# A change to a kernel

A Trainium2 kernel in raw Bass. Each change is traced through the code before it is run; then its result is given, and at the end why.

## The inputs

From the reference program:

~~~python
D_MODEL = 1024
BATCH = 1
SEQ = 256
DEPTH = 1
D_MIX = D_MODEL
N_MIXERS = 4
GROUP_W = D_MIX // N_MIXERS
HEAD_DIM = 64
N_HEADS_GROUP = GROUP_W // HEAD_DIM
QK_SCALE = HEAD_DIM ** -0.5
POOL_WINDOWS = (2, 4, 8, 16)
POOL_CH = GROUP_W // len(POOL_WINDOWS)
MAX_WINDOW = 16
RWKV_DECAY_LORA = 64
RWKV_A_LORA = 64
RWKV_GATE_LORA = 128
RWKV_COLS = 3 * GROUP_W + RWKV_DECAY_LORA + RWKV_A_LORA + RWKV_GATE_LORA
RWKV_GN_EPS = 64e-5
GLA_GATE_LORA = 16
GLA_GATE_TAU = 16.0
GLA_COLS = 4 * GROUP_W + GLA_GATE_LORA
CHUNK = 64
D_IN = GROUP_W + 4 * GROUP_W + RWKV_COLS + GLA_COLS
D_FF = 2816
NORM_EPS = 1e-6
GATE_FLOOR = 1e-30
DEPTH_2 = 2
GRID_W = 64
NA_HEADS = 16
NA_HEAD_DIM = D_MODEL // NA_HEADS
NA_WIN_H = 8
NA_WIN_W = 16
MLA_HEADS = 16
MLA_Q_LORA = D_MODEL // 4
MLA_KV_LORA = D_MODEL // 8
MLA_NOPE = 64
MLA_ROPE = 32
MLA_V = 64
ROPE_THETA = 10000.0
Q_BLOCK = 128
FFN_DIM = 2816
N_EXPERTS = 8
TOP_K = 2
EXPERT_DIM = 1792
_drawn_inputs = setup_inputs
def setup_inputs(seed=0):
    out = dict(first_inputs(seed))
    for name, value in second_inputs(seed + 1).items():
        if name != "x":
            out[name + "_2"] = value
    return out
def setup_inputs(seed=0):
    import zlib
    import numpy as np
    out = dict(_drawn_inputs(seed))
    spreads = {}
    factors = {'pool_b': 6.183,
     'rwkv_k_k': 3.78,
     'rwkv_ln_b': 8.0,
     'na_rpb_2': 4.934,
     'mla_q_norm_2': 8.0,
     'mla_kv_norm_2': 8.0,
     'final_norm_2': 5.563}
    for name, (base, spread) in spreads.items():
        noise = np.random.default_rng([zlib.crc32(name.encode()), seed]).standard_normal(out[name].shape)
        drawn = base * np.exp(spread * noise) if base else spread * noise
        out[name] = __import__('jax').numpy.asarray(drawn.astype(out[name].dtype))
    for name, factor in factors.items():
        out[name] = (out[name] * factor).astype(out[name].dtype)
    return out
~~~

## The kernel

This version passes the check below. Parts that the changes do not touch are left out, as marked.

~~~python
from contextlib import ExitStack
import numpy as np
import concourse.bass as bass
from concourse import mybir
F32 = mybir.dt.float32
F32R = mybir.dt.float32r
BF16 = mybir.dt.bfloat16
U32 = mybir.dt.uint32
ALU = mybir.AluOpType
ACT = mybir.ActivationFunctionType
AX_X = mybir.AxisListType.X
P = 128
T = 256
D = 1024
KT = D // P
NB = T // P
CW = 256
CHUNK = KT * CW
FFN_UNITS = 2816 // CW
EXPERTS = 8
EXPERT_UNITS = 1792 // CW
G = 256
GT = G // P
HD = 64
# ... lines 25 to 27 left out
MIX_TILES = 26
GLA_LORA = 16
ADA_W = 384
ADA_UNITS = 2 * 6 * D // ADA_W
MODS = 6 * KT
AH = 16
# ... lines 34 to 36 left out
QL, ROPE, QH = 256, 32, 96
# ... lines 38 to 40 left out
VECTORS = [
# ... lines 42 to 47 left out
NVEC = sum(n for _, n in VECTORS)
VEC = {}
for _name, _n in VECTORS:
    VEC[_name] = sum(VECTORS[i][1] for i in range(len(VEC)))
def shape_constants():
# ... lines 53 to 89 left out
    def pack(parts):
        at, where = 0, {}
# ... lines 92 to 96 left out
class Lane:
    def __init__(self, sem):
        self.sem, self.n, self.queue, self.seen = sem, 0, [], {}
    def mark(self):
        return (self.sem, self.n)
    def wait(self, *marks):
        for m in marks:
            if m is None:
                continue
            sem, value = m
            if value > 0 and self.seen.get(sem.name, 0) < value:
                self.seen[sem.name] = value
                self.queue.append(lambda e, s=sem, v=value: e.wait_ge(s, v))
    def step(self, make, *after):
        self.wait(*after)
        self.n += 1
        self.queue.append(lambda e: make(e).then_inc(self.sem, 1))
        return self.mark()
    def plain(self, make):
        self.queue.append(make)
    def loop(self, first, end, body):
        def run(e):
            with e.Fori(first, end) as i:
                body(e, i)
# ... lines 121 to 124 left out
def build_program(nc, a, out):
    (_, MAIN), (_, ATT) = shape_constants()
    stack = ExitStack()
    with stack:
        def sb(name, shape, dt=F32, ctx=stack):
            return ctx.enter_context(nc.sbuf_tensor("sb_" + name, shape, dt))
        def sem(name):
            return stack.enter_context(nc.semaphore(name))
        bank = [stack.enter_context(nc.psum_tensor(f"bank{i}", [P, 512], F32)) for i in range(8)]
        pe, act, dve, pool, sp = (Lane(sem("done_" + n)) for n in ("pe", "act", "dve", "pool", "sp"))
# ... lines 135 to 138 left out
        xn = sb("xn", [P, KT, T])
        xhi = sb("xhi", [P, KT, T], F32R)
        xlo = sb("xlo", [P, KT, T], F32R)
# ... lines 142 to 145 left out
        ada_raw = sb("ada_raw", [P, KT, ADA_W])
# ... lines 147 to 150 left out
        vec = sb("vec", [P, NVEC])
        rstd = sb("rstd", [P, 2, T])
        zero = sb("zero", [P, 512], BF16)
        def C(name, p0=0, p1=P):
            at, n = MAIN[name]
            return cst[p0:p1, at:at + n]
        def V(name, i=0, p0=0, p1=P):
            return vec[p0:p1, VEC[name] + i:VEC[name] + i + 1]
        ident, ones = C("ident"), C("ones")
        def dma(lane, dst, src, name, *after):
            s = sem("in_" + name)
            lane.wait(*after)
            lane.queue.append(lambda e: e.dma_start(dst, src).then_inc(s, 16))
            return (s, 16)
        def meet():
            marks = [l.mark() for l in (pe, act, dve, pool)]
            for l in (pe, act, dve, pool):
                l.wait(*marks)
            return marks
        got_x = dma(act, x[:, :, :], a["x"], "x")
        got_vec = dma(act, vec[:, :], a["vec"], "vec")
        got_cst = dma(act, cst[:, :], a["cst"], "cst")
        for l in (pe, act, dve, pool):
            l.wait(got_vec, got_cst)
        m_zero = pool.step(lambda e: e.memset(zero[:, :], 0.0))
        m_cact = act.step(lambda e: e.activation(cact[:, :], vec[:, VEC["c_2"]:VEC["c_2"] + KT], ACT.Silu), got_vec)
        dve.wait(m_cact)
        pe.wait(m_zero)
        s_raw = [sem(f"raw_landed{s}") for s in range(3)]
        s_hi = [sem(f"high_ready{s}") for s in range(3)]
        s_lo = [sem(f"low_ready{s}") for s in range(3)]
        s_used = [sem(f"weights_used{s}") for s in range(3)]
        uses = [0, 0, 0]
        for s in range(3):
            pe.plain(lambda e, s=s: e.sem_inc(s_used[s], 1))
            act.plain(lambda e, s=s: e.sem_inc(s_hi[s], 1))
            dve.plain(lambda e, s=s: e.sem_inc(s_lo[s], 1))
        def load(e, s, n, src):
            e.wait_ge(s_lo[s], n + 1)
            e.dma_start(raw[s][:, :], src).then_inc(s_raw[s], 16)
        def high(e, s, n):
            e.wait_ge(s_raw[s], 16 * n + 16)
            e.wait_ge(s_used[s], n + 1)
            e.activation(whi[s][:, :], raw[s][:, :], ACT.Copy).then_inc(s_hi[s], 1)
        def low(e, s, n):
            e.wait_ge(s_hi[s], n + 2)
            e.tensor_tensor(wlo[s][:, :], raw[s][:, :], whi[s][:, :], ALU.subtract).then_inc(s_lo[s], 1)
        def product(e, dst, w, x_parts, first, last, skip=False):
            (wh, wl), (xh, xl) = w, x_parts
            e.matmul(dst, wh, xh, start=first, stop=False, skip_group_check=skip)
            e.matmul(dst, wh, xl, start=False, stop=False, skip_group_check=skip)
            return e.matmul(dst, wl, xh, start=False, stop=last, skip_group_check=skip)
# ... lines 203 to 214 stand in the diff
        def inv_root(dst, src, scale, eps, *after):
# ... lines 216 to 239 stand in the diff
        for l, s in ((pe, s_adr), (dve, s_ada), (act, s_silu), (dve, s_mult), (dve, s_hlo)):
            l.plain(lambda e, s=s: e.sem_inc(s, 1))
# ... lines 242 to 260 stand in the diff
                e.wait_ge(s_used[C_], b0[C_] + j + 1)
                e.activation(hhi[:, :, :], h[:, :, :], ACT.Copy).then_inc(s_hhi, 1)
            def a_silu(e, j):
                e.wait_ge(s_used[A_], b0[A_] + j + 2)
                e.wait_ge(s_mult, u0 + j + 1)
                e.activation(sil[:, :, :], GATE[:, :], ACT.Silu).then_inc(s_silu, 1)
            def v_hlo(e, j):
                e.wait_ge(s_hhi, u0 + j + 1)
                e.tensor_tensor(hlo[:, :, :], h[:, :, :], hhi[:, :, :], ALU.subtract).then_inc(s_hlo, 1)
            def v_mult(e, j):
                e.wait_ge(s_used[B_], b0[B_] + j + 2)
                e.wait_ge(s_hlo, u0 + j + 1)
                e.wait_ge(s_silu, u0 + j + 2)
                if weight is None:
                    e.tensor_tensor(h[:, :, :], sil[:, :, :], UP[:, :], ALU.mult).then_inc(s_mult, 1)
                else:
                    e.tensor_tensor(h[:, :, :], sil[:, :, :], UP[:, :], ALU.mult).then_inc(s_ctmp, 1)
                    e.wait_ge(s_ctmp, j + 1)
                    e.tensor_tensor(h[:, :, :], h[:, :, :], weight(j), ALU.mult).then_inc(s_mult, 1)
            def v_ada(e, j):
                e.wait_ge(s_ada_raw, 16 * (ada_first + j) + 16)
                e.wait_ge(s_adr, ada_first + j + 1)
                c0 = (ada_first + j) * (KT - 1)
                e.tensor_scalar(ada_acc[:, :], ada_raw[:, 0, :], cact[:, 0:1], None, ALU.mult).then_inc(s_chain, 1)
                for k in range(1, KT):
                    e.wait_ge(s_chain, c0 + k)
                    e.scalar_tensor_tensor(ada_acc[:, :], ada_raw[:, k, :], cact[:, k:k + 1], ada_acc[:, :],
                                           ALU.mult, ALU.add).then_inc(s_ada if k == KT - 1 else s_chain, 1)
            def p_ada(e, j):
                e.wait_ge(s_ada, ada_first + j + 2)
                for i in range(ADA_W // P):
# ... lines 292 to 302 stand in the diff
            def p_down(e, j):
                e.wait_ge(s_lo[C_], b0[C_] + j + 2)
                e.wait_ge(s_hlo, u0 + j + 2)
                for m in range(KT):
                    for k in range(2):
                        l = product(e, bank[m // 2][:, (m % 2) * T:(m % 2 + 1) * T],
                                    wtile(C_, k * D + m * P), (hhi[:, k, :], hlo[:, k, :]),
# ... lines 310 to 316 stand in the diff
                a_silu(e, j)
                if more:
                    high(e, A_, b0[A_] + j + 1)
                    high(e, B_, b0[B_] + j + 1)
            def dve_body(e, j, more=True):
                v_hlo(e, j - 1)
                low(e, C_, b0[C_] + j - 1)
                if has_ada(j):
                    v_ada(e, j)
                if more:
                    low(e, A_, b0[A_] + j + 1)
                v_mult(e, j)
                if more:
                    low(e, B_, b0[B_] + j + 1)
            def pe_body(e, j):
                p_gate(e, j, A_, GATE, s_silu)
                p_gate(e, j, B_, UP, s_mult)
# ... lines 334 to 343 stand in the diff
                if j == 0:
                    act.plain(lambda e: a_silu(e, 0))
            act.loop(1, n - 1, act_body)
            act.plain(lambda e: act_body(e, n - 1, False))
            act.plain(lambda e: a_hhi(e, n - 1))
            act.plain(lambda e: high(e, C_, b0[C_] + n - 1))
            dve.plain(lambda e: low(e, A_, b0[A_]))
            dve.plain(lambda e: low(e, B_, b0[B_]))
            if has_ada(0):
                dve.plain(lambda e: v_ada(e, 0))
            dve.plain(lambda e: low(e, A_, b0[A_] + 1))
            dve.plain(lambda e: v_mult(e, 0))
            dve.plain(lambda e: low(e, B_, b0[B_] + 1))
            dve.loop(1, n - 1, dve_body)
# ... lines 358 to 368 stand in the diff
            pe.loop(1, n - 1, pe_body)
            pe.plain(lambda e: pe_body(e, n - 1))
            pe.plain(lambda e: p_down(e, n - 1))
            for b in range(4):
# ... lines 373 to 379 stand in the diff
                nth = uses[s]
                uses[s] += 1
                sp.plain(lambda e, s=s, nth=nth, c=c: load(e, s, nth, w[c]))
# ... lines 383 to 392 stand in the diff
                                            k == 0, k == KT - 1)
                            else:
                                o = dst[:, m * CW:(m + 1) * CW]
                                wh, wl = (z[s][:, k * CW:(k + 1) * CW] for z in (whi, wlo))
                                xh, xl = (z[:, k, m * P:(m + 1) * P] for z in (xhi, xlo))
                                l = product(e, o, (xh, xl), (wh, wl), k == 0, k == KT - 1)
                    l.then_inc(s_used[s], 1)
                pe.plain(run)
                done.append((s_used[s], nth + 2))
                if c >= 2:
                    marks.append(evac(c - 2, bank[4 + (c - 2) % 3], done[c - 2]))
            for c in range(max(n - 2, 0), n):
# ... lines 405 to 423 stand in the diff
                    if gate is None:
                        r = dve.step(lambda e, k=k, src=src: e.tensor_tensor(x[:, k, :], src, x[:, k, :], ALU.add), m)
                    else:
                        r = dve.step(lambda e, k=k, src=src: e.scalar_tensor_tensor(
                            x[:, k, :], src, gate(k), x[:, k, :], ALU.mult, ALU.add), m)
# ... lines 429 to 451 stand in the diff
            return mt
# ... lines 453 to 481 stand in the diff
                def run(e, lane=lane):
                    for item in lane.queue:
                        item(e)
                attach(run)
def token_mixer(env, m_in):
    a, sb, bank, pe, act, dve, pool = (env[n] for n in ("a", "sb", "bank", "pe", "act", "dve", "pool"))
    C, V, ident, ones, dma, meet = (env[n] for n in ("C", "V", "ident", "ones", "dma", "meet"))
    linear, square_sum, inv_root, rstd, y = (env[n] for n in ("linear", "square_sum", "inv_root", "rstd", "xn"))
    with ExitStack() as outer:
        meet()
        p = sb("p", [P, MIX_TILES, T], ctx=outer)
# ... lines 493 to 501 left out
        w_lora = [dma(act, lora[0:64, 0, :], a["rwkv_w2"], "rwkv_w2", m_z),
                  dma(act, lora[64:128, 1, :], a["rwkv_a2"], "rwkv_a2", m_z),
                  dma(act, g2[:, :], a["rwkv_g2"], "rwkv_g2"),
                  dma(act, gw2[:, :], a["gla_w2"], "gla_w2"),
                  dma(act, wga[:, :, :], a["w_in_ga"], "w_in_ga")]
        w_pool = [dma(act, wp[i % 2 * 64:i % 2 * 64 + 64, i // 2, i % 2 * 64:i % 2 * 64 + 64],
                      a["pool_w"][i], f"pool_w{i}", m_zp) for i in range(4)]
        def evac(c, b, m):
            dst = p[:, 2 * c:2 * c + 2, :]
            src = b[:, :].rearrange("p (k t) -> p k t", k=2)
# ... lines 512 to 521 stand in the diff
        for l in (pe, act, dve, pool):
            l.wait(*ready, *w_lora, *w_pool)
        def TT(lane, o, i0, i1, op, *after):
            return lane.step(lambda e: e.tensor_tensor(o, i0, i1, op), *after)
        def TS(lane, o, i0, s1, s2, op0, op1, *after):
            if op1 is None:
                return lane.step(lambda e: e.tensor_scalar(o, i0, s1, None, op0), *after)
            return lane.step(lambda e: e.tensor_scalar(o, i0, s1, s2, op0, op1), *after)
        def STT(o, i0, s, i1, op0, op1, *after):
            return dve.step(lambda e: e.scalar_tensor_tensor(o, i0, s, i1, op0, op1), *after)
        def AC(o, i, f, *after, bias=None, scale=None):
            kw = {}
            if bias is not None:
                kw["bias"] = bias
            if scale is not None:
                kw["scale"] = scale
            return act.step(lambda e: e.activation(o, i, f, **kw), *after)
        def MM(o, l, r, start, stop, *after):
            return pe.step(lambda e: e.matmul(o, l, r, start=start, stop=stop), *after)
        def to_tokens(src, dst, b, *after):
            for i in range(GT):
                for blk in range(NB):
                    o = bank[b][:, blk * T + i * P:blk * T + (i + 1) * P]
                    m = pe.step(lambda e, o=o, i=i, blk=blk: e.transpose(o, src[:, i, blk * P:(blk + 1) * P], ident),
                                *after)
# ... lines 547 to 573 left out
        def gated_attention(q, k, g, vt, dst, *after):
            with ExitStack() as c2:
# ... lines 576 to 589 left out
                for n, w in enumerate(levels):
                    e_, pair = ex[n % 2], n % 2
                    if w:
# ... lines 593 to 601 left out
                        wait = (m4, m5)
                    else:
                        kk_, qq_, wait = kf, qf, tuple(after)
                    for hh in range(MH):
                        hp, ti = hh % 2 * HD, hh // 2 * T
                        bk = bank[2 * pair + hh % 2]
                        if w < P:
                            for blk in range(NB):
                                o = bk[:, (hh // 2) * T + blk * P:(hh // 2) * T + (blk + 1) * P]
                                mm = MM(o, kk_[hp:hp + HD, ti + blk * P:ti + (blk + 1) * P],
                                        qq_[hp:hp + HD, ti + blk * P:ti + (blk + 1) * P], True, True,
                                        *wait, m_cp[pair])
                        else:
                            o = bk[:, (hh // 2) * P:(hh // 2 + 1) * P]
                            mm = MM(o, kk_[hp:hp + HD, ti:ti + P], qq_[hp:hp + HD, ti + P:ti + 2 * P],
                                    True, True, *wait, m_cp[pair])
# ... lines 618 to 643 left out
        dve.wait(pool.step(lambda e: e.memset(unit[:, :], 1.0)))
        gate = sb("gate", [P, GT, T], ctx=outer)
# ... lines 646 to 656 left out
        m1 = dve.step(lambda e: e.reciprocal(lbs[:, 2:4], lbs[:, 0:2]), m0)
        m1 = TT(dve, lbs[:, 0:2], lbs[:, 0:2], lbs[:, 2:4], ALU.mult, m1)
        m1 = TT(dve, lbs[:, 4:6], lbs[:, 0:2], lbs[:, 0:2], ALU.subtract, m1)
# ... lines 660 to 666 left out
        m1 = TS(dve, gate[:, :, :], hf, 1e-30, None, ALU.max, None, mf)
# ... lines 668 to 700 left out
        with ExitStack() as c3:
# ... lines 702 to 724 left out
            for i in range(GT):
                mc = dve.step(lambda e, i=i: e.tensor_tensor_scan(cum[:, i, :], C("chunkkeep"), gate[:, i, :], 0.0,
# ... lines 727 to 765 left out
            mt = [to_tokens(qr[:, :, 0, :], kkt[:, :, :], 3, mq1),
# ... lines 767 to 776 left out
            mc_ = sb("mc", [P, NCH, HD], ctx=c3)
# ... lines 778 to 784 left out
            for ti in range(GT):
# ... lines 786 to 788 left out
                for n, (hh, blk) in enumerate(probs):
                    if n == 2:
                        pe.wait(m[-1])
# ... lines 792 to 814 left out
                for w in (2, 4, 8, 16, 32):
                    if w == 2:
                        ml = TT(pool, akt[:, :, :], abt[:, :, :], bc4(C("level2")), ALU.mult, m_abt, mz)
                    for n in range(4):
                        mx = MM(bank[0][:, n * P:(n + 1) * P], akt[:, n, :], inv[:, n, :], True, True, ml, m_i, m_abt)
                    if w < 32:
                        ml = TT(pool, akt[:, :, :], abt[:, :, :], bc4(C(f"level{2 * w}")), ALU.mult, mx)
                    mx = AC(xx[:, :, :], b3(0), ACT.Copy, mx, m_it)
# ... lines 823 to 842 left out
                for c in (0, 2, 1):
                    if c == 1:
                        pe.wait(m2)
# ... lines 846 to 854 left out
                for c in range(NCH - 1):
                    for hh in range(2):
                        e0 = c * RCHUNK + RCHUNK - 1
                        m3_ = STT(mc_[hs(hh), c, :], C("ident")[hs(hh), hh * HD:(hh + 1) * HD],
                                  wi[hs(hh), ti, e0:e0 + 1], bank[3][hs(hh), c * HD:(c + 1) * HD],
                                  ALU.mult, ALU.add, m1)
                ms_ = dve.step(lambda e: e.tensor_copy(
                    st[:, 1:, :], bank[4][:, 0:(NCH - 1) * HD].rearrange("p (c v) -> p c v", v=HD)), m2)
                for c in (1, 2):
# ... lines 864 to 866 left out
                    ms_ = TT(dve, st[:, c + 1, :], bank[0][:, c * HD:(c + 1) * HD], st[:, c + 1, :], ALU.add, mm_)
# ... lines 868 to 871 left out
                m1 = AC(oo[:, ti, :], bank[2][:, 0:T], ACT.Copy, mo_)
                m2 = TT(dve, oo[:, ti, RCHUNK:], bank[6][:, RCHUNK:T], oo[:, ti, RCHUNK:], ALU.add, m1, mm_)
# ... lines 874 to 876 left out
            m1 = STT(oo[:, :, :], bank[0][:, :].rearrange("p (k t) -> p k t", k=2), -1.0 / HD, oo[:, :, :],
                     ALU.mult, ALU.add, m1)
            mr = head_rstd(rstd[:, :, :], oo[:, :, :], 1.0 / HD, 64e-5, m1)
            for i in range(GT):
                m1 = STT(oo[:, i, :], oo[:, i, :], V("rwkv_ln_w", i), rstd[:, i, :], ALU.mult, ALU.mult, mr)
                m1 = STT(oo[:, i, :], oo[:, i, :], V("rwkv_ln_b", i), r[:, i, :], ALU.add, ALU.add, m1)
                m_rwkv = TT(dve, r[:, i, :], oo[:, i, :], y[:, 4 + i, :], ALU.mult, m1)
            meet()
# ... lines 885 to 893 stand in the diff
def attend(env, ctx, tag, scores, values, scale, bias, m_ready, order=None):
    sb, bank, pe, act, dve, pool = (env[n] for n in ("sb", "bank", "pe", "act", "dve", "pool"))
    ident, y = env["ident"], env["xn"]
    s = [env["h"], env["sil"], sb(f"s2_{tag}", [P, NB, T], ctx=ctx)]
    pt = [env["rstd"], sb(f"pt_{tag}", [P, NB, T], ctx=ctx)]
    mx = sb(f"mx_{tag}", [P, AH, 4], ctx=ctx)
    m_exp, m_nrm, m_pv, m_tr, m_out = {}, {}, {}, {}, {}
    m_sread, m_tread = {}, {}
    def softmax(i):
# ... lines 903 to 906 left out
        if bias is not None:
            for q in range(NB):
                m1 = dve.step(lambda e, q=q: e.tensor_tensor_reduce(
                    sb_[:, q, :], bk[:, q * T:(q + 1) * T], bias[:, q, i, :], 1.0, -3e38, ALU.add, ALU.max,
                    mx[:, i, q:q + 1]), m, m_tr.get(i - 3))
            src = sb_[:, :, :]
        else:
            src = bk[:, :].rearrange("p (q t) -> p q t", q=NB)
            m1 = dve.step(lambda e: e.reduce_max(mx[:, i, 0:2], src, AX_X), m)
        m1 = dve.step(lambda e: e.tensor_scalar(mx[:, i, 0:2], mx[:, i, 0:2], -scale, None, ALU.mult), m1)
        m_sread[i] = m1
        for q in range(NB):
            m2 = act.step(lambda e, q=q: e.activation(sb_[:, q, :], src[:, q, :], ACT.Exp, bias=mx[:, i, q:q + 1],
                                                      scale=scale, accum_out=mx[:, i, 2 + q:3 + q]),
                          m1, m_tr.get(i - 3))
        if bias is None:
            m_sread[i] = m2
        m3 = dve.step(lambda e: e.reciprocal(mx[:, i, 2:4], mx[:, i, 2:4]), m2)
        for q in range(NB):
            m3 = pool.step(lambda e, q=q: e.tensor_scalar(sb_[:, q, :], sb_[:, q, :], mx[:, i, 2 + q:3 + q], None,
# ... lines 927 to 938 left out
    def weigh(i):
        hp, bk = i % 2 * HD, bank[4 + i // 2 % 2]
        for kb in range(NB):
            m = pe.step(lambda e, kb=kb: e.matmul(bk[hp:hp + HD, 0:T], values(i, kb), pt[i % 2][:, kb, :],
                                                  start=kb == 0, stop=kb == NB - 1), m_tread[i], m_out.get(i // 2 - 2))
        m_pv[i] = m
        if i % 2:
            dst, src = y[:, i // 2, :], bk[:, 0:T]
            if order is not None:
                dst, src = order(dst), src.rearrange("p (r c) -> p r c", c=GRID)
            m_out[i // 2] = act.step(lambda e: e.activation(dst, src, ACT.Copy), m)
    for i in range(AH + 2):
        if i < AH:
            softmax(i)
        if 0 <= i - 1 < AH:
# ... lines 954 to 960 stand in the diff
    assert ROWS <= WIN_H
    (_, _), (_, att) = shape_constants()
    with ExitStack() as ctx:
        marks = meet()
        q = sb("na_q", [P, 8, T], ctx=ctx)
        k = sb("na_k", [P, 8, T], ctx=ctx)
        v = sb("na_v", [P, NB, D], ctx=ctx)
        bias = sb("na_bias", [P, NB, AH, ROWS, GRID], ctx=ctx)
# ... lines 969 to 972 left out
        for qr in range(ROWS):
            for kr in range(ROWS):
                src = bass.AP(tensor=rpb.tensor, offset=rpb.offset + (WIN_H - 1 + kr - qr) * width,
                              ap=[[1, GRID], [(2 * WIN_H - 1) * width, AH], [1, GRID]])
                got.append(dma(act, bias[qr % 2 * GRID:(qr % 2 + 1) * GRID, qr // 2, :, kr, :], src,
                               f"bias{qr}{kr}", *marks))
        at = att["window"][0]
        got.append(dma(act, win[:, :], a["att"][:, at:at + GRID], "window", *marks))
        for b in range(NB):
            for j in range(AH):
                m_b = pool.step(lambda e, b=b, j=j: e.tensor_tensor(
                    bias[:, b, j], bias[:, b, j],
                    win[:, :].rearrange("p (r c) -> p r c", r=1).broadcast_to([P, ROWS, GRID]), ALU.add), *got)
        def evac_qk(c, b, m):
            dst = (q if c < 4 else k)[:, 2 * (c % 4):2 * (c % 4) + 2, :]
            src = b[:, :].rearrange("p (k t) -> p k t", k=2)
            if c < 4:
                dst, src = backwards(dst.rearrange("p k (r c) -> p (k r) c", c=GRID)), \
                    src.rearrange("p k (r c) -> p (k r) c", c=GRID)
            return dve.step(lambda e: e.tensor_scalar(dst, src, QK_SCALE if c < 4 else 1.0, None, ALU.mult), m)
# ... lines 993 to 1000 stand in the diff
            return q[hp:hp + HD, i // 2, qb * P:(qb + 1) * P], k[hp:hp + HD, i // 2, :]
        m = attend(env, ctx, "na", scores, lambda i, kb: v[:, kb, i * HD:(i + 1) * HD], 1.0,
# ... lines 1003 to 1011 stand in the diff
    square_sum, inv_root, rstd = (env[n] for n in ("square_sum", "inv_root", "rstd"))
    (_, _), (_, att) = shape_constants()
    with ExitStack() as ctx:
        marks = meet()
        tab = sb("tab", [P, sum(n for _, n in att.values())], ctx=ctx)
        wukv = sb("wukv", [P, AH * 2 * HD], ctx=ctx)
# ... lines 1018 to 1020 left out
        wuq = env["ada_raw"][:, :, :].rearrange("p k n -> p (k n)").rearrange("p (k n) -> p k n", k=2)
        got = [dma(act, tab[:, :], a["att"], "tab", *marks), dma(act, wuq, a["mla_uq"], "uq", *marks),
               dma(act, wukv[:, :], a["mla_ukv"], "ukv", *marks)]
        def A(name, n=None, p0=0, p1=P):
            at, w = att[name]
            return tab[p0:p1, at:at + (n or w)]
        rp = slice(HD, QH)
        with ExitStack() as c1:
            wd = sb("wd", [P, KT, QL + P + ROPE], ctx=c1)
            gd = dma(act, wd[:, :, :], a["mla_down"], "down", *marks)
            outs = [(bank[0][:, 0:T], 0, P), (bank[0][:, T:2 * T], P, P), (bank[1][:, 0:T], 2 * P, P),
                    (bank[2][0:ROPE, 0:T], 3 * P, ROPE)]
# ... lines 1033 to 1039 stand in the diff
            m3 = dve.step(lambda e: e.tensor_copy(kr[0:ROPE, :], bank[2][0:ROPE, 0:T]), m)
            meet()
        for l in (pe, dve, act, pool):
            l.wait(*got)
        ms = square_sum(lambda k_: lat[:, k_, :], 2, bank[3][:, 0:T], m1)
        mr = inv_root(rstd[:, 0, :], bank[3][:, 0:T], 1.0 / QL, EPS, ms)
        for i in range(2):
            m_cq = dve.step(lambda e, i=i: e.scalar_tensor_tensor(lat[:, i, :], lat[:, i, :], V("mla_q_norm_2", i),
                                                                  rstd[:, 0, :], ALU.mult, ALU.mult), mr)
        ms = square_sum(lambda k_: lat[:, 2, :], 1, bank[3][:, T:2 * T], m2, mr)
        mr = inv_root(rstd[:, 1, :], bank[3][:, T:2 * T], 1.0 / P, EPS, ms)
        m_ckv = dve.step(lambda e: e.scalar_tensor_tensor(lat[:, 2, :], lat[:, 2, :], V("mla_kv_norm_2"),
                                                          rstd[:, 1, :], ALU.mult, ALU.mult), mr)
        q = sb("mla_q", [P, AH, T], ctx=ctx)
        k = sb("mla_k", [P, AH, T], ctx=ctx)
# ... lines 1055 to 1057 left out
        m1 = dve.step(lambda e: e.tensor_tensor(kr[rp, :], bank[2][rp, 0:T], A("cos", None, HD, QH), ALU.mult), m)
        m2 = dve.step(lambda e: e.tensor_tensor(k[rp, 0, :], bank[2][rp, T:2 * T], A("sin", None, HD, QH), ALU.mult), m)
        m1 = dve.step(lambda e: e.tensor_tensor(kr[rp, :], kr[rp, :], k[rp, 0, :], ALU.add), m1, m2)
        m_kr = pool.step(lambda e: e.tensor_copy(k[rp, :, :], kr[rp, :].rearrange("p (n t) -> p n t", n=1)
                                                 .broadcast_to([ROPE, AH, T])), m1)
# ... lines 1063 to 1076 left out
        for i in range(AH // 2):
# ... lines 1078 to 1082 left out
            mk_[i] = act.step(lambda e, i=i, kb=kb: e.activation(
                k[0:HD, 2 * i:2 * i + 2, :], kb[0:HD, :].rearrange("p (h t) -> p h t", h=2), ACT.Copy), m)
# ... lines 1085 to 1091 left out
            mq_[i] = act.step(lambda e, qs=qs, qb=qb: e.activation(
                qs[0:QH], qb[0:QH, :].rearrange("p (h t) -> p h t", h=2), ACT.Copy), m)
            m = pe.step(lambda e, qs=qs, tb=tb: e.matmul(tb[0:QH, :], A("turn", QH, 0, QH), qs[0:QH],
                                                         start=True, stop=True), mq_[i], mt_.get(i - 2))
            two = lambda z: z.rearrange("p (n t) -> p n t", n=1).broadcast_to([ROPE, 2, T])
            m1 = pool.step(lambda e, qs=qs: e.tensor_tensor(qs[rp], qs[rp], two(A("cos", None, HD, QH)), ALU.mult), m)
            m2 = dve.step(lambda e, tb=tb, i=i: e.tensor_tensor(
                env["h"][rp, :, :], tb[rp, :].rearrange("p (h t) -> p h t", h=2), two(A("sin", None, HD, QH)),
                ALU.mult), m, mt_.get(i - 1))
            mt_[i] = dve.step(lambda e, qs=qs: e.tensor_tensor(qs[rp], qs[rp], env["h"][rp, :, :], ALU.add), m1, m2)
        meet()
# ... lines 1103 to 1111 stand in the diff
    E = EXPERTS
    marks = meet()
    comb = sb("comb", [P, E, T], ctx=ctx)
    wr = sb("wr", [P, KT, E], ctx=ctx)
    pr = sb("pr", [P, NB, E], ctx=ctx)
    st = sb("rst", [P, NB], ctx=ctx)
    gt = sb("rgt", [P, NB, E, E], ctx=ctx)
    eq = sb("req", [P, NB, E, E], ctx=ctx)
    got = dma(act, wr[:, :, :], a["router"], "router", *marks)
    for b in range(NB):
        for k in range(KT):
            m = pe.step(lambda e, b=b, k=k: e.matmul(bank[0][:, b * E:(b + 1) * E], xn[:, k, b * P:(b + 1) * P],
                                                     wr[:, k, :], start=k == 0, stop=k == KT - 1), got, m_in)
    m = dve.step(lambda e: e.tensor_copy(pr[:, :, :], bank[0][:, 0:NB * E].rearrange("p (b e) -> p b e", b=NB)), m)
    wide = lambda z: z.rearrange("p (b n) -> p b n", n=1).broadcast_to([P, NB, E])
    def TT(o, i0, i1, op, *after):
        return dve.step(lambda e: e.tensor_tensor(o, i0, i1, op), *after)
    m = dve.step(lambda e: e.reduce_max(st[:, :], pr[:, :, :], AX_X), m)
    m = TT(pr[:, :, :], pr[:, :, :], wide(st[:, :]), ALU.subtract, m)
# ... lines 1131 to 1136 left out
    for b in range(NB):
        other = pr[:, b, :].rearrange("p (n j) -> p n j", n=1).broadcast_to([P, E, E])
        own = pr[:, b, :].rearrange("p (j n) -> p j n", n=1).broadcast_to([P, E, E])
        m1 = TT(gt[:, b], other, own, ALU.is_gt, m)
        m2 = TT(eq[:, b], other, own, ALU.is_equal, m)
        m2 = TT(eq[:, b], eq[:, b], C("earlier").rearrange("p (e j) -> p e j", e=E), ALU.mult, m2)
# ... lines 1143 to 1145 left out
        ml = TT(pr[:, b, :], pr[:, b, :], eq[:, b, 0, :], ALU.mult, m5)
    m = normalise(ml)
    for i in range(E):
        bk = bank[1 + i // 2 % 4]
        for b in range(NB):
            mm = pe.step(lambda e, i=i, b=b, bk=bk: e.matmul(
                bk[:, (i % 2) * T + b * P:(i % 2) * T + (b + 1) * P],
                pr[:, b, i:i + 1].broadcast_to([P, P]), ident, start=True, stop=True), m)
        if i % 2:
            mc = dve.step(lambda e, i=i, bk=bk: e.tensor_copy(
# ... lines 1156 to 1164 left out
def layout(inp):
    g = {k: np.asarray(v) for k, v in inp.items()}
    (main, _), (att, _) = shape_constants()
    tiles = lambda w: w.reshape(-1, P, w.shape[-1]).transpose(1, 0, 2)
    vec = np.concatenate([g[n].reshape(-1, P).T for n, _ in VECTORS], axis=1)
    w_in = g["w_in"][0]
    qkv = g["na_w_qkv_2"][0]
    ada = g["w_ada_2"].reshape(2, KT, P, 6 * D // ADA_W, ADA_W).transpose(0, 3, 2, 1, 4)
# ... lines 1173 to 1180 left out
        "w_in": column_chunks(w_in[:, :MIX_TILES * P]), "w_in_ga": tiles(w_in[:, MIX_TILES * P:]),
# ... lines 1182 to 1189 left out
        "router": tiles(g["moe_w_router_2"][0]),
# ... lines 1191 to 1203 left out
~~~

## The check

Each version is built for the chip and then run in the instruction-level simulator with its race detector on. The run must end, and the outputs must be finite and agree with the reference within bounds. A version can fail by a data race, a semaphore race, a deadlock, NaN or inf, wrong values, a read of memory that it has not written, or a refusal by the build. The simulator fills memory that was never written with NaN and refuses most reads of bytes that still belong to an earlier tile.

## Change 1, to the kernel above

~~~diff
--- before.py
+++ after.py
@@ -203,12 +203,11 @@
         def wtile(s, at):
             return whi[s][:, at:at + P], wlo[s][:, at:at + P]
         def square_sum(src, tiles, dst, *after):
-            last = None
+            marks = []
             for k in range(tiles):
+                mine = (after[k],) if len(after) == tiles else after
                 m = act.step(lambda e, k=k: e.activation(sil[:, k % 2, :], src(k), ACT.Square),
-                             *after, pe.mark() if k < 2 else marks[k - 2])
-                if k == 0:
-                    marks = []
+                             *mine, marks[k - 2] if k >= 2 else None)
                 marks.append(pe.step(lambda e, k=k: e.matmul(dst, ones, sil[:, k % 2, :],
                                                              start=k == 0, stop=k == tiles - 1), m))
             return marks[-1]
@@ -216,24 +215,30 @@
             m = dve.step(lambda e: e.tensor_scalar(dst, src, scale, eps, ALU.mult, ALU.add), *after)
             m = act.step(lambda e: e.activation(dst, dst, ACT.Sqrt), m)
             return dve.step(lambda e: e.reciprocal(dst, dst), m)
-        def norm(gain, shift, *after):
+        def norm(gain, shift, after, *also):
+            act.wait(*also)
+            dve.wait(*also)
             m = square_sum(lambda k: x[:, k, :], KT, bank[6][:, 0:T], *after)
             m_r = inv_root(rstd[:, 0, :], bank[6][:, 0:T], 1.0 / D, EPS, m)
+            parts = []
             for k in range(KT):
                 m = dve.step(lambda e, k=k: e.scalar_tensor_tensor(
                     xn[:, k, :], x[:, k, :], gain(k), rstd[:, 0, :], ALU.mult, ALU.mult), m_r)
                 if shift is not None:
                     m = dve.step(lambda e, k=k: e.tensor_scalar_add(xn[:, k, :], xn[:, k, :], shift(k)), m)
                 m = act.step(lambda e, k=k: e.activation(xhi[:, k, :], xn[:, k, :], ACT.Copy), m)
-                m = dve.step(lambda e, k=k: e.tensor_tensor(xlo[:, k, :], xn[:, k, :], xhi[:, k, :],
-                                                            ALU.subtract), m)
-            return m
+                parts.append(dve.step(lambda e, k=k: e.tensor_tensor(
+                    xlo[:, k, :], xn[:, k, :], xhi[:, k, :], ALU.subtract), m))
+            return parts
         def split_xn(m):
-            for k in range(0, KT, 4):
-                mh = act.step(lambda e, k=k: e.activation(xhi[:, k:k + 4, :], xn[:, k:k + 4, :], ACT.Copy), m)
-                ml = dve.step(lambda e, k=k: e.tensor_tensor(xlo[:, k:k + 4, :], xn[:, k:k + 4, :],
-                                                             xhi[:, k:k + 4, :], ALU.subtract), mh)
-            return ml
+            parts = []
+            for k in range(0, KT, 2):
+                mh = act.step(lambda e, k=k: e.activation(xhi[:, k:k + 2, :], xn[:, k:k + 2, :], ACT.Copy),
+                              *(m[k:k + 2] if isinstance(m, list) else (m,)))
+                ml = dve.step(lambda e, k=k: e.tensor_tensor(xlo[:, k:k + 2, :], xn[:, k:k + 2, :],
+                                                             xhi[:, k:k + 2, :], ALU.subtract), mh)
+                parts += [ml, ml]
+            return parts
         s_silu, s_mult, s_hhi, s_hlo = sem("silu_done"), sem("mult_done"), sem("h_high"), sem("h_low")
         s_ada_raw, s_ada, s_chain, s_adr = sem("ada_landed"), sem("ada_partial"), sem("ada_chain"), sem("ada_summed")
         s_ctmp = sem("h_before_weighting")
@@ -242,19 +247,20 @@
         units_before = [0]
         GATE, UP, MODP = bank[4], bank[5], bank[7]
         A_, B_, C_ = 0, 1, 2
-        def ffn(w, n, ada_first, ada_n, weight, ready, ada_after=None):
+        def ffn(w, n, ada_first, ada_n, weight, parts, free, ada_after=None):
             u0 = units_before[0]
             units_before[0] += n
             b0 = list(uses)
             for s in range(3):
                 uses[s] += n
             has_ada = lambda j: ada_n > 0 and (not isinstance(j, int) or j < ada_n)
-            def sp_unit(e, j):
+            def sp_in(e, j):
                 load(e, A_, b0[A_] + j, w[j, 0])
                 load(e, B_, b0[B_] + j, w[j, 1])
-                if has_ada(j):
-                    e.wait_ge(s_ada, ada_first + j + 1)
-                    e.dma_start(ada_raw[:, :, :], a["ada"][ada_first + j]).then_inc(s_ada_raw, 16)
+            def sp_ada(e, j):
+                e.wait_ge(s_ada, ada_first + j + 1)
+                e.dma_start(ada_raw[:, :, :], a["ada"][ada_first + j]).then_inc(s_ada_raw, 16)
+            def sp_down(e, j):
                 load(e, C_, b0[C_] + j, w[j, 2])
             def a_hhi(e, j):
                 e.wait_ge(s_mult, u0 + j + 2)
@@ -292,11 +298,13 @@
                     l = e.matmul(MODP[:, bass.ds((ada_first + j) * (ADA_W // P) + i, 1)],
                                  ada_acc[:, i * P:(i + 1) * P], ones[:, 0:1], start=True, stop=True)
                 l.then_inc(s_adr, 1)
-            def p_gate(e, j, s, dst, free_sem):
+            def p_gate(e, j, s, dst, free_sem, parts=None):
                 e.wait_ge(s_lo[s], b0[s] + j + 2)
                 e.wait_ge(free_sem, u0 + j + 1)
                 for m in range(CW // P):
                     for k in range(KT):
+                        if parts is not None and m == 0:
+                            e.wait_ge(*parts[k])
                         l = product(e, dst[:, m * T:(m + 1) * T], wtile(s, k * CW + m * P),
                                     (xhi[:, k, :], xlo[:, k, :]), k == 0, k == KT - 1)
                 l.then_inc(s_used[s], 1)
@@ -310,7 +318,10 @@
                                     False, False, skip=True)
                 l.then_inc(s_used[C_], 1)
             def sp_body(e, j):
-                sp_unit(e, j)
+                sp_in(e, j + 1)
+                if has_ada(j):
+                    sp_ada(e, j)
+                sp_down(e, j)
             def act_body(e, j, more=True):
                 a_hhi(e, j - 1)
                 high(e, C_, b0[C_] + j - 1)
@@ -334,10 +345,16 @@
                 p_down(e, j - 1)
                 if has_ada(j):
                     p_ada(e, j)
+            sp.plain(lambda e: sp_in(e, 0))
+            sp.plain(lambda e: sp_in(e, 1))
             sp.wait(ada_after)
-            sp.plain(lambda e: sp_unit(e, 0))
+            if has_ada(0):
+                sp.plain(lambda e: sp_ada(e, 0))
+            sp.plain(lambda e: sp_down(e, 0))
             sp.loop(1, n - 1, sp_body)
-            sp.plain(lambda e: sp_unit(e, n - 1))
+            if has_ada(n - 1):
+                sp.plain(lambda e: sp_ada(e, n - 1))
+            sp.plain(lambda e: sp_down(e, n - 1))
             for j in (0, 1):
                 act.plain(lambda e, j=j: high(e, A_, b0[A_] + j))
                 act.plain(lambda e, j=j: high(e, B_, b0[B_] + j))
@@ -358,11 +375,11 @@
             dve.plain(lambda e: dve_body(e, n - 1, False))
             dve.plain(lambda e: v_hlo(e, n - 1))
             dve.plain(lambda e: low(e, C_, b0[C_] + n - 1))
-            pe.wait(*ready)
+            pe.wait(*free)
             for b in range(4):
                 pe.plain(lambda e, b=b: e.matmul(bank[b][:, :], zero[:, 0:P], zero[:, :], start=True, stop=False,
                                                  skip_group_check=True))
-            pe.plain(lambda e: p_gate(e, 0, A_, GATE, s_silu))
+            pe.plain(lambda e: p_gate(e, 0, A_, GATE, s_silu, parts))
             pe.plain(lambda e: p_gate(e, 0, B_, UP, s_mult))
             if has_ada(0):
                 pe.plain(lambda e: p_ada(e, 0))
@@ -373,7 +390,7 @@
                 m = pe.step(lambda e, b=b: e.matmul(bank[b][:, :], zero[:, 0:P], zero[:, :], start=False,
                                                     stop=True, skip_group_check=True))
             return m
-        def linear(w, n, operand, evac, ready, form="channels"):
+        def linear(w, n, evac, parts, form="channels"):
             marks, done = [], []
             for c in range(n):
                 s = c % 3
@@ -383,10 +400,12 @@
                 act.plain(lambda e, s=s, nth=nth: high(e, s, nth))
                 dve.plain(lambda e, s=s, nth=nth: low(e, s, nth))
                 dst = bank[4 + s]
-                pe.wait(*ready, (s_lo[s], nth + 2), marks[c - 3] if c >= 3 else None)
-                def run(e, s=s, dst=dst):
+                pe.wait((s_lo[s], nth + 2), marks[c - 3] if c >= 3 else None)
+                def run(e, s=s, dst=dst, c=c):
                     for m in range(2):
                         for k in range(KT):
+                            if c == 0 and m == 0:
+                                e.wait_ge(*parts[k])
                             if form == "channels":
                                 o = dst[:, m * T:(m + 1) * T]
                                 l = product(e, o, wtile(s, k * CW + m * P), (xhi[:, k, :], xlo[:, k, :]),
@@ -405,19 +424,19 @@
                 marks.append(evac(c, bank[4 + c % 3], done[c]))
             return marks
         def add_half(m):
+            r = []
             for b in range(4):
-                r = dve.step(lambda e, b=b: e.scalar_tensor_tensor(
+                r += 2 * [dve.step(lambda e, b=b: e.scalar_tensor_tensor(
                     x[:, 2 * b:2 * b + 2, :], bank[b][:, :].rearrange("p (k t) -> p k t", k=2), 0.5,
-                    x[:, 2 * b:2 * b + 2, :], ALU.mult, ALU.add), m)
+                    x[:, 2 * b:2 * b + 2, :], ALU.mult, ALU.add), m)]
             return r
         def add_gated(gate, m):
-            for k in range(KT):
-                r = dve.step(lambda e, k=k: e.scalar_tensor_tensor(
-                    x[:, k, :], bank[k // 2][:, (k % 2) * T:(k % 2 + 1) * T], gate(k), x[:, k, :],
-                    ALU.mult, ALU.add), m)
-            return r
+            return [dve.step(lambda e, k=k: e.scalar_tensor_tensor(
+                x[:, k, :], bank[k // 2][:, (k % 2) * T:(k % 2 + 1) * T], gate(k), x[:, k, :],
+                ALU.mult, ALU.add), m) for k in range(KT)]
         def add_chunks(gate):
             def evac(c, b, m):
+                r = None
                 for i in range(2):
                     k = 2 * c + i
                     src = b[:, i * T:(i + 1) * T]
@@ -429,23 +448,23 @@
                 return r
             return evac
         env = dict(locals())
-        m = norm(lambda k: V("norm_ffn1", k), None, got_x)
-        m = ffn(a["ffn1"], FFN_UNITS, 0, FFN_UNITS, None, [m])
-        m = add_half(m)
-        m = norm(lambda k: V("norm_mix", k), None, m)
-        m = token_mixer(env, m)
-        m = norm(lambda k: V("norm_ffn2", k), None, m)
-        m = ffn(a["ffn2"], FFN_UNITS, FFN_UNITS, FFN_UNITS, None, [m], m)
-        m = add_half(m)
-        mm = square_sum(lambda k: x[:, k, :], KT, bank[6][:, 0:T], m)
+        m = norm(lambda k: V("norm_ffn1", k), None, [got_x])
+        m = ffn(a["ffn1"], FFN_UNITS, 0, FFN_UNITS, None, m, [])
+        mx = add_half(m)
+        m = norm(lambda k: V("norm_mix", k), None, mx)
+        mx = token_mixer(env, m)
+        m = norm(lambda k: V("norm_ffn2", k), None, mx)
+        m = ffn(a["ffn2"], FFN_UNITS, FFN_UNITS, FFN_UNITS, None, m, [], mx[-1])
+        mx = add_half(m)
+        mm = square_sum(lambda k: x[:, k, :], KT, bank[6][:, 0:T], *mx)
         mm = inv_root(rstd[:, 0, :], bank[6][:, 0:T], 1.0 / D, EPS, mm)
-        for k in range(KT):
-            m = dve.step(lambda e, k=k: e.scalar_tensor_tensor(x[:, k, :], x[:, k, :], V("norm_final", k),
-                                                               rstd[:, 0, :], ALU.mult, ALU.mult), mm)
+        mx = [dve.step(lambda e, k=k: e.scalar_tensor_tensor(x[:, k, :], x[:, k, :], V("norm_final", k),
+                                                             rstd[:, 0, :], ALU.mult, ALU.mult), mm)
+              for k in range(KT)]
         def take_mod(layer, pieces):
+            b = VEC["b_ada_2"] + layer * MODS
             mt = dve.step(lambda e: e.tensor_tensor(mod[:, layer, :], MODP[:, layer * MODS:(layer + 1) * MODS],
-                                                    vec[:, VEC["b_ada_2"] + layer * MODS:VEC["b_ada_2"] + (layer + 1) * MODS],
-                                                    ALU.add), (s_adr, pieces + 1))
+                                                    vec[:, b:b + MODS], ALU.add), (s_adr, pieces + 1))
             for part in (1, 4):
                 sl = mod[:, layer, part * KT:(part + 1) * KT]
                 mt = dve.step(lambda e, sl=sl: e.tensor_scalar_add(sl, sl, 1.0), mt)
@@ -453,29 +472,31 @@
         def M(layer, part):
             return lambda k: mod[:, layer, part * KT + k:part * KT + k + 1]
         mt = take_mod(0, 2 * FFN_UNITS)
-        m = norm(M(0, 1), M(0, 0), m, mt)
-        m = neighbourhood(env, M(0, 2), m)
-        m = norm(M(0, 4), M(0, 3), m)
-        m = ffn(a["ffn3"], FFN_UNITS, 2 * FFN_UNITS, ADA_UNITS - 2 * FFN_UNITS, None, [m])
-        m = add_gated(M(0, 5), m)
+        m = norm(M(0, 1), M(0, 0), mx, mt)
+        mx = neighbourhood(env, M(0, 2), m)
+        m = norm(M(0, 4), M(0, 3), mx)
+        m = ffn(a["ffn3"], FFN_UNITS, 2 * FFN_UNITS, ADA_UNITS - 2 * FFN_UNITS, None, m, [])
+        mx = add_gated(M(0, 5), m)
         mt = take_mod(1, ADA_UNITS)
-        m = norm(M(1, 1), M(1, 0), m, mt)
-        m = latent(env, M(1, 2), m)
-        m = norm(M(1, 4), M(1, 3), m)
+        m = norm(M(1, 1), M(1, 0), mx, mt)
+        mx = latent(env, M(1, 2), m)
+        m = norm(M(1, 4), M(1, 3), mx)
         with ExitStack() as ctx:
-            comb, m = router(env, ctx, m)
+            comb, mc = router(env, ctx, m[-1])
             m = ffn(a["moe"], EXPERTS * EXPERT_UNITS, 0, 0,
                     lambda j: comb[:, bass.ds(j // EXPERT_UNITS, 1), :].broadcast_to([P, 2, T])
                     if not isinstance(j, int) else
-                    comb[:, j // EXPERT_UNITS:j // EXPERT_UNITS + 1, :].broadcast_to([P, 2, T]), [m])
-        m = add_gated(M(1, 5), m)
-        mm = square_sum(lambda k: x[:, k, :], KT, bank[6][:, 0:T], m)
+                    comb[:, j // EXPERT_UNITS:j // EXPERT_UNITS + 1, :].broadcast_to([P, 2, T]), m, [mc])
+        mx = add_gated(M(1, 5), m)
+        mm = square_sum(lambda k: x[:, k, :], KT, bank[6][:, 0:T], *mx)
         mm = inv_root(rstd[:, 0, :], bank[6][:, 0:T], 1.0 / D, EPS, mm)
+        stored = []
         for k in range(KT):
             m = dve.step(lambda e, k=k: e.scalar_tensor_tensor(xn[:, k, :], x[:, k, :], V("final_norm_2", k),
                                                                rstd[:, 0, :], ALU.mult, ALU.mult), mm)
-        stored = dma(sp, out, xn[:, :, :], "stored", m)
-        sp.wait(stored)
+            if k % 4 == 3:
+                stored.append(dma(sp, out[:, k - 3:k + 1, :], xn[:, k - 3:k + 1, :], f"stored{k}", m))
+        sp.wait(*stored)
         with nc.Block() as block:
             for lane, attach in ((sp, block.sync), (act, block.scalar), (dve, block.vector),
                                  (pe, block.tensor), (pool, block.gpsimd)):
@@ -512,10 +533,10 @@
             if c % 2:
                 return act.step(lambda e: e.activation(dst, src, ACT.Copy), m)
             return dve.step(lambda e: e.tensor_copy(dst, src), m)
-        em = linear(a["w_in"], MIX_TILES // 2, None, evac, [m_in])
+        em = linear(a["w_in"], MIX_TILES // 2, evac, m_in)
         for k in range(KT):
             mga = pe.step(lambda e, k=k: e.matmul(bank[3][0:GLA_LORA, 0:T], wga[:, k, :], y[:, k, :],
-                                                  start=k == 0, stop=k == KT - 1), w_lora[4], m_in)
+                                                  start=k == 0, stop=k == KT - 1), w_lora[4], m_in[-1])
         mga = act.step(lambda e: e.activation(ga[:, :], bank[3][0:GLA_LORA, 0:T], ACT.Copy), mga)
         meet()
         ready = list(em) + [mga]
@@ -885,9 +906,9 @@
         for j, t0 in enumerate((0, 2, 10, 18)):
             m = dve.step(lambda e, j=j, t0=t0: e.tensor_copy(y[:, 2 * j:2 * j + 2, :], p[:, t0:t0 + 2, :]))
         m = env["split_xn"](m)
-        m = linear(a["w_out"], 4, None, env["add_chunks"](None), [m])
+        m = linear(a["w_out"], 4, env["add_chunks"](None), m)
         meet()
-    return m[-1]
+    return [z for z in m for _ in range(2)]
 def backwards(ap):
     step, n = ap.ap[-1]
     return bass.AP(tensor=ap.tensor, offset=ap.offset + step * (n - 1), ap=[*ap.ap[:-1], [-step, n]])
@@ -954,7 +975,7 @@
             transposed(i - 1)
         if 0 <= i - 2 < AH:
             weigh(i - 2)
-    return m_out[AH // 2 - 1]
+    return [m_out[i] for i in range(AH // 2)]
 def neighbourhood(env, gate, m_in):
     a, sb, bank, act, dve, pool = (env[n] for n in ("a", "sb", "bank", "act", "dve", "pool"))
     dma, meet, linear = (env[n] for n in ("dma", "meet", "linear"))
@@ -993,8 +1014,8 @@
         def evac_v(c, b, m):
             dst = v[:, :, c * CW:(c + 1) * CW]
             return act.step(lambda e: e.activation(dst, b[:, :].rearrange("p (b n) -> p b n", b=NB), ACT.Copy), m)
-        m1 = linear(a["na_qk"], 8, None, evac_qk, [m_in])
-        m2 = linear(a["na_v"], 4, None, evac_v, [m_in] + m1, form="tokens")
+        m1 = linear(a["na_qk"], 8, evac_qk, m_in)
+        m2 = linear(a["na_v"], 4, evac_v, m_in, form="tokens")
         meet()
         def scores(i, qb):
             hp = i % 2 * HD
@@ -1003,9 +1024,9 @@
                    bias[:, :, :, :, :].rearrange("p b h r c -> p b h (r c)"), [*m1, *m2, m_b],
                    lambda z: backwards(z.rearrange("p (r c) -> p r c", c=GRID)))
         m = env["split_xn"](m)
-        m = linear(a["na_o"], 4, None, env["add_chunks"](gate), [m])
+        m = linear(a["na_o"], 4, env["add_chunks"](gate), m)
         meet()
-    return m[-1]
+    return [z for z in m for _ in range(2)]
 def latent(env, gate, m_in):
     a, sb, bank, pe, act, dve, pool = (env[n] for n in ("a", "sb", "bank", "pe", "act", "dve", "pool"))
     dma, meet, linear, V, y = (env[n] for n in ("dma", "meet", "linear", "V", "xn"))
@@ -1033,7 +1054,7 @@
             for o, at, n in outs:
                 for k_ in range(KT):
                     m = pe.step(lambda e, o=o, at=at, n=n, k_=k_: e.matmul(
-                        o, wd[:, k_, at:at + n], y[:, k_, :], start=k_ == 0, stop=k_ == KT - 1), gd, m_in)
+                        o, wd[:, k_, at:at + n], y[:, k_, :], start=k_ == 0, stop=k_ == KT - 1), gd, m_in[-1])
             m1 = act.step(lambda e: e.activation(lat[:, 0:2, :], bank[0][:, :].rearrange("p (k t) -> p k t", k=2),
                                                  ACT.Copy), m)
             m2 = act.step(lambda e: e.activation(lat[:, 2, :], bank[1][:, 0:T], ACT.Copy), m)
@@ -1103,9 +1124,9 @@
         m = attend(env, ctx, "mla", lambda i, qb: (q[0:QH, i, qb * P:(qb + 1) * P], k[0:QH, i, :]),
                    lambda i, kb: v[:, kb, i * HD:(i + 1) * HD], float(QH) ** -0.5, None, [m_kr, m_v])
         m = env["split_xn"](m)
-        m = linear(a["mla_o"], 4, None, env["add_chunks"](gate), [m])
+        m = linear(a["mla_o"], 4, env["add_chunks"](gate), m)
         meet()
-    return m[-1]
+    return [z for z in m for _ in range(2)]
 def router(env, ctx, m_in):
     a, sb, bank, pe, act, dve = (env[n] for n in ("a", "sb", "bank", "pe", "act", "dve"))
     dma, meet, C, ident, xn = (env[n] for n in ("dma", "meet", "C", "ident", "xn"))
~~~

### Trace

1. The hunks, in order.
 - `square_sum`: per-tile marks when `len(after) == tiles`; `pe.mark()` dropped for k<2. Touches `sil` and the destination bank.
 - `norm`: takes a list plus `*also`, returns 8 marks. `split_xn`: 4 pieces of 2 tiles, returns 8 marks.
 - `ffn` SP side: `sp_unit` split into `sp_in`, `sp_ada`, `sp_down`, with A and B loaded one unit ahead. Touches `raw`, `ada_raw`, `s_lo`, `s_ada`.
 - `p_gate`: per-k waits in unit 0. `pe.wait(*ready)` becomes `pe.wait(*free)` ahead of the zero matmuls on banks 0-3.
 - `linear`: per-k waits for c==0, m==0; `ready` gone. Banks 4-6.
 - `add_half`, `add_gated`, `attend` and the mixers return lists. The main sequence is rewired, with `ada_after` = `mx[-1]`.
 - The final store becomes two DMAs.
 - `na_v` no longer waits for `m1`; the router gets `m[-1]`.

2. List lengths. `add_half` gives 4×2 = 8 marks, `add_gated` 8, the `norm_final` comprehension 8. The mixers give `[z for z in m for _ in range(2)]` over 4 chunk marks = 8, chunk c covering tiles 2c and 2c+1. `add_chunks` returns the i=1 mark, a larger count on the same DVE semaphore, so it covers i=0. `[got_x]` has length 1, so all tiles wait for it. In `latent`, the calls are 2 tiles with 1 mark and 1 tile with 2 marks; neither matches, so all marks are waited. Any call inside the omitted mixer lines cannot be judged.

3. `sil` without `pe.mark()`. Could Square k=0 overwrite `sil[:,0]` while a matmul or `v_mult` still reads it? After an FFN, `mx[0]` is a DVE step that waits for the last PE step, and TensorE matmuls complete in program order. The last `v_mult` was awaited by `a_hhi` on ScalarE through `s_mult`. After a mixer, `meet()` joins all four lanes. Before the norm that follows `norm_final`, `mx[0]` follows `mm`, which follows the previous sum's last matmul. In `latent`, the second call waits for `mr`, downstream of the first. Tiles k>=2 use `marks[k-2]`. Closed.

4. `norm` reads of x and writes of xn, xhi and rstd. `m_r` follows the last matmul, which follows all eight Squares, each after its own x mark, so every x tile is final. Bank 6 is rewritten only after `mx[0]`; its last readers are `inv_root` (before `mx`) or a linear evacuation (before `meet()`). `mt` reaches both engines by `act.wait(*also)` and `dve.wait(*also)`. Closed.

5. SP order, n=11. Prologue: A0, B0, A1, B1, ada0, C0. Loop j=1..9: A(j+1), B(j+1), ada(j), C(j). Tail: ada(10) if any, C10. The last loop trip loads unit 10, so each load occurs once and indices stay within n.
 Does A1 or B1 wait for something behind it? `load` of A1 needs `s_lo[A_]` >= b0+2, given by low A0; B1 needs low B0. DVE runs low A0 and low B0 before `v_ada(0)`. No cycle.
 Middle trip j=5: B6 needs low B5, at the end of `dve_body(4)`, after `v_mult(4)`. That needs ada4 and C3, both issued in earlier trips. ada5 needs `v_ada(4)`, also there. C5 needs low C4, which `dve_body(5)` runs before `v_ada(5)`. No cycle.
 Last: C10 needs low C9 in `dve_body(10)`, with A10 and B10 loaded at j=9. In ffn3, ada_n = 32−22 = 10, so loop units up to 9 have ada and `has_ada(10)` is false on every engine. In the MoE ada_n=0.

6. `ada_after`. In ffn2 A0..B1 are issued before it; `raw` is gated by `s_lo` alone, as `linear` loads are. ada0 waits for `mx[-1]`, a DVE step after the mixer's `meet()` that precedes the `y` copies, so mixer use of `ada_raw` before that meeting is finished. The wait cannot deadlock: DVE reaches it without ffn2 loads. Closed.

7. FFN waits on PE. Zero matmuls on banks 0-3 run with free=[] for ffn1, ffn2 and ffn3. ffn1 has no earlier user; the others follow a mixer's closing `meet()`. The MoE passes `[mc]`, covering router reads of banks 0-4 as the former `ready` did. Gate A at m=0 visits all k, each with `e.wait_ge(*parts[k])`; m=1, gate B and later units follow on the same queue. Closed.

8. `linear` after `attend`. `weigh(12)` and later use bank 4, the last pair bank 5, and ScalarE reads them into `m_out[6]` and `m_out[7]`. Could linear c=0 overwrite bank 4 once only `parts[0]` is met? `parts[0]` is a DVE step waiting for `mh` of piece 0. That ScalarE step is queued after every `m_out` step, so its `done_act` value exceeds theirs and can be reached only after all have incremented. The early part orders all bank reads. Piece k needs tiles k and k+1, `m[k:k+2]`. After the token mixer m is a tuple, handled by `isinstance`.

9. `na_v` straight after `na_qk`. Chunks 6 and 7 of `na_qk` sit in banks 4 and 5, chunk 5 in bank 6. `na_v` c=0 writes bank 4 with `marks[c-3]` None, and `m1` is gone. Is the DVE read of evac(6) ordered before it? PE waits for `(s_lo[s], nth + 2)`, and this increment comes from the `low` queued on DVE for `na_v` c=0. evac_qk is always `dve.step`, and both evac(6) and evac(7) are placed by the trailing loop of the first `linear`, before that `low`. The PSUM page of the Trainium skill says VectorE's queue is strict FIFO, and the VectorE page that the next op does not start until the pipe empties. The VectorE page's warning concerns data read back on the same engine; here the earlier access is a finished read. So the low's increment follows the bank reads; c=1 on bank 5 and c=2 on bank 6 follow likewise. What remains is that this order rests on queue order across two semaphores rather than on a mark.

10. Other reads. `mga` and the `wd` matmuls wait for `m_in[-1]`, the last xlo step, after every xn tile. The router does the same. `na_v` reads xhi and xlo, already awaited by PE in `na_qk`.

11. Final store. At k=3 the DMA waits for tile 3's DVE mark and reads tiles 0-3; DVE then writes tiles 4-7, disjoint bytes. k=7 covers the rest. Names `stored3` and `stored7` give distinct semaphores, both waited by SP. The slices of `out` match the shape of `xn`, which the whole store already required. One semaphore is added.

12. Weighing. No fault follows from the printed lines. The riskiest new access is `na_v` chunk 0 writing bank 4 without `m1`, closed by `pe.wait((s_lo[s], nth + 2), ...)` with the `low` queued behind evac(6) on DVE. Residual risk is a detector that does not credit that order, or an omitted caller of `square_sum`. The forecast is a pass.

Verdict before the run: it passes the check (chance of passing: 86 in 100).

### Result

The version passed the check.

## Why change 1 passed

A near version failed with a data race:

~~~text
RaceCondition: Single-core race (core 0)
READ(sb_xn) without proper synchronization with prior op WRITE(sb_xn) which is Activation instruction #359, but this READ is only synchronized with Activation instructions through #358.
Prior Instruction I-1055 : ACT Activation wait:S[done_pe]>=638 out=[dt.float32@sb_xn_set+1855:[[2048, 128], [64, 4], [-1, 64]]] in=[dt.float32@bank5_set:[[512, 128], [1, 256]], 0, 1, 0] func=ActivationFunctionType.Copy  update:S[done_act]++1
[cut]
~~~

From that version to this one:

~~~diff
--- before.py
+++ after.py
@@ -235,5 +235,5 @@
             for k in range(0, KT, 2):
                 mh = act.step(lambda e, k=k: e.activation(xhi[:, k:k + 2, :], xn[:, k:k + 2, :], ACT.Copy),
-                              m[k] if isinstance(m, list) else m)
+                              *(m[k:k + 2] if isinstance(m, list) else (m,)))
                 ml = dve.step(lambda e, k=k: e.tensor_tensor(xlo[:, k:k + 2, :], xn[:, k:k + 2, :],
                                                              xhi[:, k:k + 2, :], ALU.subtract), mh)
~~~

The place where it could most easily have broken is `split_xn` after `attend`, which now returns one ScalarE mark for each tile of `xn`. Each piece reads two tiles, `xn[:, k:k + 2, :]`, so its wait must cover both tiles' marks. `*(m[k:k + 2] if isinstance(m, list) else (m,))` gives both. The near version passed only `m[k]`.

Its message fits the last piece. The write starts at element 1855 = 7·256 + 63, which is tile 7 walked backwards by `backwards` in `neighbourhood`, read out of `bank5`. That is `m_out[7]`, Activation #359. The read was synchronised only through #358, one short of that write; whether #358 is `m_out[6]` itself or a later ScalarE step depends on lines that are left out. The reader is likely the ScalarE Copy for k = 6; the message names only `sb_xn`.

Writer and likely reader share one queue, and that did not help. The rule from the message is that the read must be synchronised with Activation instructions through the write itself, here #359. The skill's VectorE page reports stale same-engine reads without a semaphore, including a ScalarE case where an accumulator output feeds the next `scale`. In the kernel before the change, `attend` returned only `m_out[AH // 2 - 1]`, the highest count, which covered every tile.

The per-tile waits in `p_gate` and `linear` hold because `parts` has eight entries and PE waits for each before tile k is read. In `norm` it is ScalarE that waits, inside `square_sum`, for the mark of tile k before it squares that tile.

On a chip. No chip run of this version is shown, and a pass in the simulator leaves that open.

The trace in hindsight. The forecast was right. Step 8 closes the real risk with "Piece k needs tiles k and k+1, `m[k:k+2]`", though it gives this one line and does not raise the same-engine read after write.

Step 9 is false in "the next op does not start until the pipe empties": the VectorE page adds that a next op that is not held starts earlier, and calls the gap no data-visibility fence.

The pass settles, for the checker only, the doubt about `na_v` chunk 0 on bank 4 without `m1`, and that about omitted callers of `square_sum`. Step 7 rests on left-out lines for what `mc` from `router` covers. Step 5's counts hold: 32 − 22 = 10 ada units in ffn3, and unit 10 loaded once.

To carry over. When one final mark is replaced by a list of marks per tile, check that each consumer waits for the mark of every tile that its slice reads, or for a higher count that covers it, also where writer and reader share an engine.
